# A change to a kernel

A Trainium2 kernel in Tile for eight cores. Each change is traced through the code before it is run; then its result is given, and at the end why.

## The inputs

From the reference program:

~~~python
D_MODEL = 1024
BATCH = 1
SEQ = 2048
DEPTH = 1
MIX_WIDTH = D_MODEL
SSD_WIDTH = MIX_WIDTH // 2
SSD_HEADDIM = 64
SSD_HEADS = SSD_WIDTH // SSD_HEADDIM
SSD_GROUPS = 2
SSD_STATE = 128
SSD_CONV = 5
SSD_CHUNK = 128
RWKV_WIDTH = MIX_WIDTH - SSD_WIDTH
RWKV_HEADSIZE = 64
RWKV_HEADS = RWKV_WIDTH // RWKV_HEADSIZE
DECAY_LORA = 64
ICLR_LORA = 64
GATE_LORA = 128
D_FF = 4 * D_MODEL
ALPHA = float((2 * DEPTH) ** 0.25)
BETA = float((8 * DEPTH) ** -0.25)
LN_EPS = 1e-5
RMS_EPS = 1e-5
GN_EPS = 64e-5
SSD_XBC = SSD_WIDTH + 2 * SSD_GROUPS * SSD_STATE
SSD_COLS = SSD_WIDTH + SSD_XBC + 2 * SSD_HEADS
RWKV_COLS = 3 * RWKV_WIDTH + DECAY_LORA + ICLR_LORA + GATE_LORA
IN_COLS = SSD_COLS + RWKV_COLS
kernel_name = "hymba_ssd_rwkv7_deepnorm_encoder"
_first_inputs = setup_float32
_narrow_inputs = setup_float32
~~~

The reference program's inputs, by name, type and shape, before any split over the cores:

~~~text
x: bfloat16 [1, 2048, 1024]
ln0_g: bfloat16 [1024]
ln0_b: bfloat16 [1024]
w_in: bfloat16 [1, 1024, 3344]
conv_w: bfloat16 [1, 5, 1024]
conv_b: bfloat16 [1, 1024]
dt_bias: bfloat16 [1, 2, 8]
a_log: bfloat16 [1, 2, 8]
d_skip: bfloat16 [1, 8]
ssd_norm_g: bfloat16 [1, 512]
mu_rwkv: bfloat16 [1, 1792]
w0: bfloat16 [1, 2, 512]
w_up: bfloat16 [1, 2, 64, 512]
a0: bfloat16 [1, 2, 512]
a_up: bfloat16 [1, 2, 64, 512]
g_up: bfloat16 [1, 128, 512]
k_k: bfloat16 [1, 512]
k_a: bfloat16 [1, 512]
r_k: bfloat16 [1, 8, 64]
lnx_g: bfloat16 [1, 512]
lnx_b: bfloat16 [1, 512]
w_out: bfloat16 [1, 1024, 1024]
ln1_g: bfloat16 [1, 1024]
ln1_b: bfloat16 [1, 1024]
w_fc: bfloat16 [1, 1024, 4096]
w_proj: bfloat16 [1, 4096, 1024]
ln2_g: bfloat16 [1, 1024]
ln2_b: bfloat16 [1, 1024]
~~~

## The kernel

This version passes the check below. Parts that the changes do not touch are left out, as marked.

~~~python
import numpy as np
import concourse.bass as bass
import concourse.tile as tile
from concourse import mybir
BF = mybir.dt.bfloat16
F32 = mybir.dt.float32
AF = mybir.ActivationFunctionType
ALU = mybir.AluOpType
AX = mybir.AxisListType
CORES = ("core_a", "core_b", "hbm")
GRP = [list(range(8))]
ALPHA = float(2 ** 0.25)
LN_EPS = 1e-5
RMS_EPS = 1e-5
GN_EPS = 64e-5
NEG = -30000.0
LWS = -float(np.exp(-0.5))
def input_shard_spec():
    return {
        "w_up": (None, None, None, CORES),
        "a_up": (None, None, None, CORES),
        "w0": (None, None, CORES),
# ... lines 23 to 31 left out
def dbg(tc, name, ap):
    pass
def _consts():
# ... lines 35 to 46 left out
    def add(name, a):
        nonlocal off
        a = np.broadcast_to(a, (128, a.shape[1])).astype(np.float32)
        cols[name] = (off, a.shape[1])
        parts.append(a)
        off += a.shape[1]
    add("ident", (p == f128).astype(np.float32))
    add("identd", np.concatenate([p == f128 % 64, p == 64 + f128 % 64], 1).astype(np.float32))
    add("mask1", np.concatenate([-strict, -incl], 1))
    add("mask2", np.concatenate([strict, incl], 1))
# ... lines 57 to 60 left out
    add("mneg", np.concatenate([np.where(p <= f128, 0, NEG), np.where(p >= f128, 0, NEG)], 1))
    add("blk", same.astype(np.float32))
    add("i64", i64)
    import ml_dtypes
    return np.concatenate(parts, 1).astype(ml_dtypes.bfloat16), cols
def kernel(tc, ins, outs):
# ... lines 67 to 69 left out
    NCST = cst_np.shape[1]
# ... lines 71 to 77 left out
    P = tc.sbuf_pool(name="persist", bufs=1)
    pp = P.__enter__()
    PS = tc.psum_pool(name="ps", bufs=8)
    ps = PS.__enter__()
    def psum(dtype=F32, n=512):
        return ps.tile([128, n if dtype == F32 else 1024], dtype, tag="b", name="pb")
    state = {"i": 0}
    def evac(out_, in_, eng=None):
        if eng is None:
            state["i"] ^= 1
            eng = "v" if state["i"] else "s"
        if eng == "v":
            nc.vector.tensor_copy(out_, in_)
        else:
            nc.scalar.copy(out_, in_)
    mm = nc.tensor.matmul
    V = nc.vector
    S = nc.scalar
    G = nc.gpsimd
    def bc(ap, shape):
        return ap.to_broadcast(shape)
    cst = pp.tile([128, NCST], BF, name="cst")
    def C(name, a=0, b=None):
        o, n = ccol[name]
        b = n if b is None else b
        return cst[:, o + a:o + b]
    ident = C("ident")
    WQ = tc.sbuf_pool(name="wqa", bufs=1)
    wqa = WQ.__enter__()
    RP = tc.sbuf_pool(name="recv", bufs=1)
    rp = RP.__enter__()
    P1 = tc.sbuf_pool(name="ph1", bufs=1, side="right")
    p1 = P1.__enter__()
    xt = p1.tile([128, 2, 1024], BF, name="xt")
    for j in range(2):
        nc.sync.dma_start(out=xt[:, j, :], in_=x[0, bass.ds(pid * 256 + j * 128, 128), :])
    xh = p1.tile([4, 1024], BF, name="xh")
    nc.sync.dma_start(out=xh[0:2, :], in_=x[0, bass.ds((pid * 256 + 2046) % 2048, 2), :])
    nc.sync.dma_start(out=xh[2:4, :], in_=x[0, bass.ds((pid * 256 + 256) % 2048, 2), :])
    prm = p1.tile([30, 128], BF, name="prm")
    prc = p1.tile([52, 128], BF, name="prc")
    prb = p1.tile([25, 128], BF, name="prb")
    def rows(ap, p=128):
        return ap.rearrange("(k p) -> k p", p=p)
# ... lines 122 to 125 left out
    MS = tc.manual_schedule(engines={mybir.EngineType.Activation})
# ... lines 127 to 136 left out
    edge = p1.tile([128, 2], F32, name="edge")
    nc.sync.dma_start(out=edge[:], in_=edge_dram[bass.ds(pid, 1), :, :].rearrange("o p e -> (o p) e"))
    w_in = ins["w_in"]
    def load_w(name, a, b, split=1):
        t = p1.tile([128, 8, b - a], BF, name=name)
        n = (b - a) // split
        for i in range(split):
            nc.sync.dma_start(out=t[:, :, i * n:i * n + n], in_=w_in[0, :, a + i * n:a + i * n + n].rearrange("(k p) c -> p k c", p=128))
        return t
# ... lines 146 to 151 left out
    wzg = wqa.tile([128, 8, 1024], BF, tag="wq", name="wzg")
    nc.sync.dma_start(out=wzg[:, :, 0:512], in_=w_in[0, :, 0:512].rearrange("(k p) c -> p k c", p=128))
    nc.sync.dma_start(out=wzg[:, :, 512:640], in_=w_in[0, :, 3216:3344].rearrange("(k p) c -> p k c", p=128))
    gup = pp.tile([128, 512], BF, name="gup")
# ... lines 156 to 164 left out
    w0z = pp.tile([128, 128], BF, name="w0z")
    V.memset(w0z[:], 0.0)
    qg(out=w0z[0:1, :], in_=ins["w0"].rearrange("o d k -> o (d k)"))
    wupz = pp.tile([128, 2, 128], BF, name="wupz")
# ... lines 169 to 171 left out
    dtb = p1.tile([128, 16], BF, name="dtb")
    qg(out=dtb[:], in_=ins["dt_bias"].rearrange("o d h -> o (d h)").to_broadcast([128, 16]))
    ab_ = pp.tile([128, 4], BF, name="ab_")
    qg(out=ab_[:, 0:1], in_=ins["d_skip"][0:1, :].to_broadcast([128, 1]))
    qg(out=ab_[:, 1:3], in_=ins["a_log"][0:1, :, 0].to_broadcast([128, 2]))
    lnx = pp.tile([128, 2, 64], BF, name="lnx")
    qg(out=lnx[:, 0, :], in_=ins["lnx_g"][0:1, :].to_broadcast([128, 64]))
    qg(out=lnx[:, 1, :], in_=ins["lnx_b"][0:1, :].to_broadcast([128, 64]))
    epsc = pp.tile([128, 6], F32, name="epsc")
    V.memset(epsc[:, 0:1], LN_EPS)
    V.memset(epsc[:, 1:2], GN_EPS)
    V.memset(epsc[:, 2:3], float(10 * np.log(2.0)))
    V.memset(epsc[:, 3:4], 1.0)
    V.memset(epsc[:, 4:5], LN_EPS / (ALPHA * ALPHA))
    V.memset(epsc[:, 5:6], RMS_EPS)
    def layer_stats(srcs, np_, tagp, pool, neps=0):
        st = pool.tile([128, 2, 6], F32, tag="bst" + tagp, name="bst")
        mv = pool.tile([128, 4], F32, tag="bmv" + tagp, name="bmv")
        for hh in range(2):
            V.bn_stats(st[0:np_, hh, :], srcs[hh])
        V.bn_aggr(mv[0:np_, 0:2], st[0:np_].rearrange("p a b -> p (a b)"))
        S.activation(mv[0:np_, 2:3], mv[0:np_, 1:2], AF.Ln, bias=epsc[0:np_, neps:neps + 1], scale=1.0)
        S.activation(mv[0:np_, 2:3], mv[0:np_, 2:3], AF.Exp, scale=-0.5)
        return mv
    xn = p1.tile([128, 2, 1024], BF, name="xn")
    xnh = p1.tile([4, 1024], BF, name="xnh")
# ... lines 198 to 202 left out
    pf = p1.tile([128, 30], F32, name="pf")
    ppm = psum(BF)
    nc.tensor.transpose(ppm[:, 0:30], prm[:], ident[0:30, 0:30])
    V.tensor_copy(pf[:], ppm[:, 0:30])
    hT = pp.tile([128, 8, 260], BF, name="hT")
    ph = psum(BF)
    for kt in range(8):
        pt = psum(BF)
        for j in range(2):
            nc.tensor.transpose(pt[:, j * 128:j * 128 + 128], xn[:, j, kt * 128:kt * 128 + 128], ident)
        if kt % 2:
            S.activation(hT[:, kt, 2:258], pt[:, 0:256], AF.Identity, bias=pf[:, 8 + kt:9 + kt], scale=pf[:, kt:kt + 1])
        else:
            V.tensor_scalar(hT[:, kt, 2:258], pt[:, 0:256], pf[:, kt:kt + 1], pf[:, 8 + kt:9 + kt], ALU.mult, ALU.add)
    for kt in range(8):
        nc.tensor.transpose(ph[:, kt * 4:kt * 4 + 4], xnh[:, kt * 128:kt * 128 + 128], ident[0:4, 0:4])
    hh_ = p1.tile([128, 8, 4], F32, name="hh_")
    V.tensor_tensor(hh_[:], ph[:, 0:32].rearrange("p (k c) -> p k c", k=8), bc(pf[:, 0:8].unsqueeze(2), [128, 8, 4]), ALU.mult)
# ... lines 221 to 224 left out
    tp = p1.tile([128, 14, 2], BF, name="tp")
    V.tensor_scalar(tp[:, :, 0], pf[:, 16:30], 0.5, None, ALU.mult)
    V.tensor_scalar(tp[:, :, 1], pf[:, 16:30], -1.0, 1.0, ALU.mult, ALU.add)
    pfc = p1.tile([128, 52], F32, name="pfc")
    ppm = psum(BF)
    nc.tensor.transpose(ppm[:, 0:52], prc[:], ident[0:52, 0:52])
    V.tensor_copy(pfc[:], ppm[:, 0:52])
    cwb = p1.tile([128, 40], BF, name="cwb")
    V.tensor_copy(cwb[:], pfc[:, 12:52])
    dgp = p1.tile([128, 6, 2, 128], BF, name="dgp")
    dgrk = p1.tile([128, 8, 2, 256], BF, name="dgrk")
    dg5 = p1.tile([128, 40, 128], BF, name="dg5")
    V.tensor_tensor(dgp[:, 4:6].rearrange("p i s c -> p (i s) c"), bc(ident[:, None, :], [128, 4, 128]),
                    bc(tp[:, 12:14, :].rearrange("p i s -> p (i s)").unsqueeze(2), [128, 4, 128]), ALU.mult)
    for lo in (0, 4, 1, 5, 2, 6, 3, 7):
        V.tensor_tensor(dgrk[:, lo], bc(C("identd")[:, None, :], [128, 2, 256]),
                        bc(tp[:, lo, :].unsqueeze(2), [128, 2, 256]), ALU.mult)
    G.tensor_tensor(dgp[:, 0:4].rearrange("p i s c -> p (i s) c"), bc(ident[:, None, :], [128, 8, 128]),
                    bc(tp[:, 8:12, :].rearrange("p i s -> p (i s)").unsqueeze(2), [128, 8, 128]), ALU.mult)
    for q in range(5):
        G.tensor_tensor(dg5[:, q * 8:q * 8 + 8, :], bc(ident[:, None, :], [128, 8, 128]),
                        bc(cwb[:, q * 8:q * 8 + 8].unsqueeze(2), [128, 8, 128]), ALU.mult)
    NA = 896
    NB = 648
    sA = p1.tile([128, 8, NA], BF, name="sA")
    sB32 = p1.tile([128, 8, NB // 2], F32, name="sB32")
    sB = sB32[:].bitcast(BF)
    RA = rp.tile([128, 8, NA], BF, name="RA")
    RB32 = rp.tile([128, 8, NB // 2], F32, name="RB32")
    RB = RB32[:].bitcast(BF)
    gs = pp.tile([128, 2, 512], BF, name="gs")
    zs = pp.tile([128, 2, 512], BF, name="zs")
    up = tc.sbuf_pool(name="up", bufs=4, side="right")
    upp = up.__enter__()
    def proj(w, c0, eng=None):
        pq = psum()
        for kt in range(8):
            mm(pq[:, 0:260], w[:, kt, c0:c0 + 128], hT[:, kt, :], start=kt == 0, stop=kt == 7)
        u = upp.tile([128, 260], BF, tag="u", name="u")
        evac(u[:], pq[:, 0:260], eng)
        return u
    def nsum(u, pool=None):
        sm = (pool or upp).tile([128, 256], BF, tag="nb", name="nb")
        V.tensor_tensor(sm[:], u[:, 1:257], u[:, 3:259], ALU.add)
        return sm
    def fir3(po, u, sm, dg, a=0, b=128, t0=0, t1=256):
        mm(po, dg[:, 1, a:b], u[:, 2 + t0:2 + t1], start=True, stop=False)
        mm(po, dg[:, 0, a:b], sm[:, t0:t1], start=False, stop=True)
    def fir5(po, u, i, a=0, b=128, t0=0, t1=256):
        for j in range(5):
            mm(po, dg5[:, j * 8 + i, a:b], u[:, j + t0:j + t1], start=j == 0, stop=j == 4)
    S.preload_act_table_set("silu_and_others")
    def a2a(dst, src):
        with tc.collective(replica_groups=GRP, shared_outs=[dst[:]], sems=1) as cc:
            (recv,) = cc.sems
            inc = cc.remote_dma_broadcast_einops(dst[:], src, remote_sem=recv, rearrange="R p S f -> S p R f")
            cc.wait_inc(recv, inc, acquire=[dst[:]])
    def f_rk(i, o, hp, en):
        def f(u):
            po = psum()
            sm = nsum(u)
            for e in range(2):
                fir3(po[:, e * 256:e * 256 + 256], u, sm, dgrk[:, i], e * 128, e * 128 + 128)
            evac(sA[:, 2 * hp:2 * hp + 2, o:o + 256], po[:].rearrange("p (e t) -> p e t", e=2), en)
        return f
    wat = p1.tile([128, 256], BF, name="wat")
    def f_wa(u):
        po = psum()
        fir3(po[:, 0:256], u, nsum(u), dgp[:, 4])
        V.tensor_copy(wat[64:128, :], po[64:128, 0:256])
        S.activation(wat[0:64, :], po[0:64, 0:256], AF.Tanh)
        V.tensor_copy(sA[:, :, 512:768], bc(wat[:, None, :], [128, 8, 256]))
    def f_v(hp):
        def f(u):
            po = psum()
            sm = nsum(u)
            for e in range(2):
                for t in range(2):
                    fir3(po[t * 64:t * 64 + 64, e * 128:e * 128 + 128], u, sm, dgp[:, hp], e * 64, e * 64 + 64, t * 128, t * 128 + 128)
            evac(sA[:, 2 * hp:2 * hp + 2, 768:896], po[:, 0:256].rearrange("p (e t) -> p e t", e=2), "v")
            if hp == 3:
                a2a(RA, sA[:])
        return f
    def f_x(hp):
        def f(u):
            po = psum()
            for e in range(2):
                for t in range(2):
                    fir5(po[t * 64:t * 64 + 64, e * 128:e * 128 + 128], u, hp, e * 64, e * 64 + 64, t * 128, t * 128 + 128)
            for e in range(2):
                h = 2 * hp + e
                S.activation(sB[:, h, 0:128], po[:, e * 128:e * 128 + 128], AF.Silu, bias=pfc[:, h:h + 1])
        return f
    def f_bc(i):
        def f(u):
            po = psum()
            fir5(po[:, 0:256], u, 4 + i)
            g_, o_ = i % 2, 128 + (i // 2) * 256
            bct = upp.tile([128, 256], BF, tag="bct", name="bct")
            S.activation(bct[:], po[:, 0:256], AF.Silu, bias=pfc[:, 8 + i:9 + i])
            V.tensor_copy(sB[:, g_ * 4:g_ * 4 + 4, o_:o_ + 256], bc(bct[:, None, :], [128, 4, 256]))
            if i == 3:
                a2a(RB32, sB32[:])
        return f
    def f_dt():
        pd = psum()
        for j in range(2):
            for kt in range(8):
                mm(pd[:, j * 16:j * 16 + 16], hT[:, kt, 2 + j * 128:130 + j * 128], w_xb[:, kt, 1024:1040], start=kt == 0, stop=kt == 7)
        dtu = p1.tile([128, 2, 16], F32, name="dtu")
        V.tensor_tensor(dtu[:], pd[:, 0:32].rearrange("p (j c) -> p j c", j=2), bc(dtb[:, None, :], [128, 2, 16]), ALU.add)
        V.tensor_copy(sB32[:, :, 320:324].rearrange("p h (j d) -> p h j d", j=2), dtu[:].rearrange("p j (d h) -> p h j d", d=2))
    dgg = pp.tile([128, 2, 128], BF, name="dgg")
# ... lines 338 to 346 left out
        jobs.append((w_xb, hp * 128, "v", f_x(hp)))
    for i in range(4):
        jobs.append((w_xb, 512 + i * 128, "v", f_bc(i)))
    pend = []
    for n_, (w, c0, en, f) in enumerate(jobs):
        if n_ == 17:
            f_dt()
        pend.append((proj(w, c0, en), f))
        if len(pend) > 2:
            u, f = pend.pop(0)
            f(u)
    for u, f in pend:
        f(u)
    pfb = pp.tile([128, 25], F32, name="pfb")
    ppm = psum(BF)
    nc.tensor.transpose(ppm[:, 0:25], prb[:], ident[0:25, 0:25])
    V.tensor_copy(pfb[:], ppm[:, 0:25])
    rkb = pp.tile([128, 1], BF, name="rkb")
    V.tensor_copy(rkb[:], pfb[:, 24:25])
    ka1 = pp.tile([128, 1], F32, name="ka1")
    V.tensor_scalar(ka1[:], pfb[:, 23:24], -1.0, 1.0, ALU.mult, ALU.add)
    nsg = pp.tile([128, 4], F32, name="nsg")
    V.tensor_scalar(nsg[:], pfb[:, 16:20], 1.0 / ALPHA, None, ALU.mult)
    sig_all = rp.tile([128, 4, 512], BF, name="sig_all")
    a_all = rp.tile([128, 4, 512], BF, name="a_all")
    for g in range(4):
        pw = psum()
        mm(pw[:].rearrange("p (i c) -> p i c", i=4), C("ones"), bc(w0z[:, None, :], [128, 4, 128]), start=True, stop=False)
        for i in range(4):
            tt = g * 4 + i
            mm(pw[:, i * 128:i * 128 + 128], RA[:, tt // 2, 512 + (tt % 2) * 128:640 + (tt % 2) * 128], wupz[:, 0, :], start=False, stop=i == 3)
        S.activation(sig_all[:, g, :], pw[:], AF.Sigmoid)
        pa = psum()
        mm(pa[:], wupz[:, 1, :], RA[:, 2 * g:2 * g + 2, 512:768], start=True, stop=True)
        S.activation(a_all[:, g, :], pa[:], AF.Sigmoid, bias=pfb[:, 21:22])
    S.preload_act_table_set("natural_log_exp_and_others")
    MS.__exit__(None, None, None)
    up.__exit__(None, None, None)
    P1.__exit__(None, None, None)
    dbg(tc, "RA", RA)
    dbg(tc, "RB", RB32)
    dbg(tc, "zs", zs)
    dbg(tc, "gs", gs)
    def fc_src(q):
        return ins["w_fc"][0, :, q * 1024:q * 1024 + 1024].rearrange("(k p) c -> p k c", p=128)
    def pj_src(q):
        return ins["w_proj"][0, q * 1024:q * 1024 + 1024, :].rearrange("(k p) c -> p k c", p=128)
    def wload(pool, name, src, after=None):
        t = pool.tile([128, 8, 1024], BF, tag="wq", name=name)
        if after is not None:
            V.tensor_copy(t[0:1, 0, 0:1], after)
        nc.sync.dma_start(out=t[:], in_=src)
        return t
    M2 = tc.sbuf_pool(name="mix", bufs=1, side="right")
    m2 = M2.__enter__()
    T2 = tc.sbuf_pool(name="tmp", bufs=1, side="right")
    t2 = T2.__enter__()
    H = [slice(0, 64), slice(64, 128)]
    def c8(ap):
        return ap.rearrange("p (c t) -> p c t", c=8)
    def c4(ap):
        return ap.rearrange("p r (c t) -> p r c t", c=4)
    def q4(ap):
        return ap.rearrange("p (r c) t -> p r c t", r=2)
    def q2(ap):
        return ap.rearrange("p (r t) -> p r t", r=2)
    Vt = m2.tile([128, 16, 64], BF, name="Vt")
    pt = psum(BF)
    for r in range(8):
        nc.tensor.transpose(pt[:, r * 128:r * 128 + 128], RA[:, r, 768:896], ident)
    V.tensor_copy(Vt[:].rearrange("p i v -> p (i v)"), pt[:])
    Vd = m2.tile([128, 32, 64], BF, name="Vd")
    for hf in range(2):
        for c2 in range(2):
            pv = psum()
            mm(pv[:], C("identd", c2 * 128, c2 * 128 + 128), Vt[:, hf * 8:hf * 8 + 8, :], start=True, stop=True)
            evac(Vd[:].rearrange("p (i e) v -> p i e v", e=2)[:, hf * 8:hf * 8 + 8, c2, :], c8(pv[:]))
    AT = m2.tile([128, 32, 64], BF, name="AT")
    Mst = m2.tile([128, 32, 64], BF, name="Mst")
    Qst = m2.tile([128, 32, 64], BF, name="Qst")
    Zst = m2.tile([128, 32, 64], BF, name="Zst")
    Yp = m2.tile([128, 16, 64], F32, name="Yp")
    Dst = m2.tile([128, 32], F32, name="Dst")
    bon = m2.tile([128, 16], F32, name="bon")
    V.memset(Zst[:, 0, :], 0.0)
    gsr = m2.tile([128, 256], BF, name="gsr")
    def zgate():
        pq = psum()
        for kt in range(8):
            mm(pq[:, 0:260], wzg[:, kt, 512:640], hT[:, kt, :], start=kt == 0, stop=kt == 7)
        u = m2.tile([128, 260], BF, name="ug")
        evac(u[:], pq[:, 0:260], "s")
        yield
        po = psum()
        fir3(po[:, 0:256], u, nsum(u, m2), dgg)
        evac(gsr[:], po[:, 0:256], "s")
        yield
        for j in range(2):
            pz = psum()
            for kt in range(8):
                mm(pz[:], hT[:, kt, 2 + j * 128:130 + j * 128], wzg[:, kt, 0:512], start=kt == 0, stop=kt == 7)
            evac(zs[:, j, :], pz[:], "s")
            yield
    GR = {}
    def T(name, shape=(128, 512), dt=BF, bufs=2):
        return t2.tile(list(shape), dt, tag=name, name=name, bufs=bufs)
    EP = [m2.tile([128, 8, 68], BF, name="Ep%d" % i) for i in range(2)]
    for t in EP:
        V.memset(t[:, :, 1:67:65], 1.0)
    def prologue(g):
        n_ep = {0: 0, 3: 1, 1: 0, 2: 1}[g]
        cs = slice(g * 8, g * 8 + 8)
        R2 = RA[:, 2 * g:2 * g + 2, 0:256]
        K2 = RA[:, 2 * g:2 * g + 2, 256:512]
        pcum = psum()
        for i in range(4):
            for d in range(2):
                mm(pcum[d * 64:d * 64 + 64, i * 128:i * 128 + 128], sig_all[:, g, i * 128 + d * 64:i * 128 + d * 64 + 64],
                   C("trib", d * 128, d * 128 + 128), start=True, stop=True)
        K2k = T("K2k")
        V.tensor_scalar(q2(K2k[:]), K2, pfb[:, 22:23], None, ALU.mult)
        yield
        sq = T("sq", bufs=1)
        S.activation(sq[:], K2k[:], AF.Square)
        pss = psum()
        mm(pss[:], C("blk"), sq[:], start=True, stop=True)
        Ep = EP[n_ep]
        S.activation(Ep[:, :, 2:66], c8(pcum[:]), AF.Exp, scale=LWS)
        En = T("En")
        S.activation(En[:], pcum[:], AF.Exp, scale=-LWS)
        S.activation(Dst[0:64, cs], c8(pcum[0:64, :])[:, :, 63], AF.Exp, scale=LWS)
        S.activation(Dst[64:128, 24 - 8 * g:32 - 8 * g][:, ::-1], c8(pcum[64:128, :])[:, :, 0], AF.Exp, scale=LWS)
        ssf = T("ssf", dt=F32, bufs=1)
        V.tensor_scalar(ssf[:], pss[:], 1e-24, None, ALU.max)
        S.activation(ssf[:], ssf[:], AF.Ln, scale=float(2 ** 20))
        rn = T("rn")
        S.activation(rn[:], ssf[:], AF.Exp, bias=epsc[:, 2:3], scale=-0.5)
        yield
        kd = T("kd", bufs=1)
        V.tensor_scalar(kd[:], a_all[:, g, :], pfb[:, 23:24], ka1[:], ALU.mult, ALU.add)
        V.tensor_tensor(q2(kd[:]), q2(kd[:]), K2, ALU.mult)
        kp = T("kp", (128, 8, 64), bufs=4)
        V.tensor_tensor(kp[:], c8(kd[:]), c8(En[:]), ALU.mult)
        PR = T("PR", (128, 8, 2, 64), bufs=4)
        V.tensor_tensor(q4(PR[:, :, 1, :]), c4(R2), q4(Ep[:, :, 2:66]), ALU.mult)
        KK = T("KK")
        V.tensor_tensor(KK[:], K2k[:], rn[:], ALU.mult)
        V.tensor_tensor(PR[0:64, :, 0, :], c8(KK[0:64, :]), Ep[0:64, :, 1:65], ALU.mult)
        V.tensor_tensor(PR[64:128, :, 0, :], c8(KK[64:128, :]), Ep[64:128, :, 3:67], ALU.mult)
        bb = T("bb")
        V.tensor_tensor(bb[:], KK[:], a_all[:, g, :], ALU.mult)
        qT = T("qT", (128, 8, 64), bufs=4)
        GR[g] = (kp, PR, qT)
        V.tensor_tensor(qT[:], c8(bb[:]), c8(En[:]), ALU.mult)
        bm = T("bm", bufs=1)
        V.tensor_tensor(q2(bm[:]), R2, q2(kd[:]), ALU.mult)
        pbo = psum()
        for i in range(4):
            mm(pbo[:, i:i + 1], bm[:, i * 128:i * 128 + 128], rkb[:], start=True, stop=True)
        V.tensor_copy(bon[:, g * 4:g * 4 + 4], pbo[:, 0:4])
        pass
        yield
    def group(g):
        cs = slice(g * 8, g * 8 + 8)
        kp, PR, qT = GR[g]
        G1 = T("G1", (128, 8, 128), bufs=2)
        G2 = T("G2", (128, 8, 128), bufs=2)
        for hb in range(2):
            for (dst, lt, mk) in ((G1, qT, "mask1"), (G2, kp, "mask2")):
                pk = psum()
                for c in range(4):
                    for sl in H:
                        mm(pk[sl, c * 128:c * 128 + 128], lt[sl, hb * 4 + c, :], PR[sl, hb * 4 + c, :, :], start=True, stop=True)
                V.tensor_tensor(dst[:, hb * 4:hb * 4 + 4, :], pk[:].rearrange("p (c t) -> p c t", c=4), bc(C(mk)[:, None, :], [128, 4, 128]), ALU.mult)
                yield
        MT = T("MT", (128, 8, 64), bufs=4)
        pt = psum(BF)
        for c in range(8):
            for sl in H:
                nc.tensor.transpose(pt[sl, c * 64:c * 64 + 64], G1[sl, c, 0:64], C("i64")[sl, :])
        evac(MT[:], c8(pt[:, 0:512]), "s")
        TT = T("TT", (128, 8, 64), bufs=4)
        V.tensor_tensor(TT[:], G1[:, :, 0:64], bc(C("i64")[:, None, :], [128, 8, 64]), ALU.add)
        yield
        X = T("X", (128, 8, 128), bufs=2)
        kht = T("kht", (128, 8, 64), bufs=2)
        nqt = T("nqt", (128, 8, 64), bufs=2)
        def side(k):
            if k < 3:
                src = (kp[:], qT[:], PR[:, :, 0, :])[k]
                pt = psum(BF)
                for c in range(8):
                    for sl in H:
                        nc.tensor.transpose(pt[sl, c * 64:c * 64 + 64], src[sl, c, :], C("i64")[sl, :])
                if k == 0:
                    evac(kht[:], c8(pt[:, 0:512]), "s")
                elif k == 1:
                    S.activation(nqt[:], c8(pt[:, 0:512]), AF.Copy, scale=-1.0)
                else:
                    evac(X[:, :, 0:64], c8(pt[:, 0:512]), "s")
            elif k == 3:
                pk = psum()
                for c in range(8):
                    for sl in H:
                        mm(pk[sl, c * 64:c * 64 + 64], G2[sl, c, 0:64], Vd[sl, g * 8 + c, :], start=True, stop=True)
                evac(X[:, :, 64:128], c8(pk[:]), "s")
        Mv = G1[:, :, 0:64]
        for lvl in range(5):
# ... lines 555 to 559 left out
            MTn = T("MT", (128, 8, 64), bufs=4)
            evac(MTn[:], c8(pmt[:]), "s")
            if not last:
                pm = psum()
                for c in range(8):
                    for sl in H:
                        mm(pm[sl, c * 64:c * 64 + 64], MT[sl, c, :], Mv[sl, c, :], start=True, stop=True)
                Mn = T("Mn", (128, 8, 64), bufs=4)
                evac(Mn[:], c8(pm[:]), "s" if g in (0, 1) else "v")
            yield
            side(lvl)
            yield
            ptt = psum()
            for c in range(8):
                for sl in H:
                    mm(ptt[sl, c * 64:c * 64 + 64], MTn[sl, c, :], TT[sl, c, :], start=True, stop=True)
            TTn = T("TT", (128, 8, 64), bufs=4)
            V.tensor_tensor(TTn[:], c8(ptt[:]), TT[:], ALU.add)
            TT, MT = TTn, MTn
            if not last:
                Mv = Mn[:]
            yield
        WU = T("WU", (128, 8, 128), bufs=2)
        for hb in range(2):
            pk = psum()
            for c in range(4):
                for sl in H:
                    mm(pk[sl, c * 128:c * 128 + 128], TT[sl, hb * 4 + c, :], X[sl, hb * 4 + c, :], start=True, stop=True)
            evac(WU[:, hb * 4:hb * 4 + 4, :], pk[:].rearrange("p (c t) -> p c t", c=4), "sv"[hb])
            yield
        pm = psum()
        for c in range(8):
            for sl in H:
                mm(pm[sl, c * 64:c * 64 + 64], WU[sl, c, 0:64], nqt[sl, c, :], start=True, stop=True)
        evac(Mst[:, cs, :], c8(pm[:]), "s")
        yield
        pq = psum()
        for c in range(8):
            for sl in H:
                mm(pq[sl, c * 64:c * 64 + 64], kht[sl, c, :], Vd[sl, g * 8 + c, :], start=True, stop=False)
                mm(pq[sl, c * 64:c * 64 + 64], nqt[sl, c, :], WU[sl, c, 64:128], start=False, stop=True)
        evac(Qst[:, cs, :], c8(pq[:]), "s")
        yield
        pat = psum()
        for c in range(8):
            for sl in H:
                mm(pat[sl, c * 64:c * 64 + 64], WU[sl, c, 0:64], G1[sl, c, 64:128], start=True, stop=True)
        V.tensor_tensor(AT[:, cs, :], c8(pat[:]), PR[:, :, 1, :], ALU.add)
        yield
        py = psum()
        for c in range(8):
            c2, i = c % 2, c // 2
            o = py[c2 * 64:c2 * 64 + 64, i * 64:i * 64 + 64]
            mm(o, G2[:, c, 64:128], Vd[:, g * 8 + c, :], start=True, stop=False)
            mm(o, G1[:, c, 64:128], WU[:, c, 64:128], start=False, stop=True)
        evac(Yp[:, g * 4:g * 4 + 4, :], py[:, 0:256].rearrange("p (i v) -> p i v", i=4), "s")
        yield
    def chain(i0, i1):
        for i in range(i0, i1):
            pz = psum()
            for sl, c in ((H[0], i), (H[1], 31 - i)):
                mm(pz[sl, 0:64], C("i64")[sl, :], Qst[sl, c, :], start=True, stop=i == 0)
            if i:
                for sl, c in ((H[0], i), (H[1], 31 - i)):
                    mm(pz[sl, 0:64], C("i64")[sl, :], Zst[sl, i, :], start=False, stop=False)
                    mm(pz[sl, 0:64], Mst[sl, c, :], Zst[sl, i, :], start=False, stop=True)
            V.tensor_scalar(Zst[:, i + 1, :], pz[:, 0:64], Dst[:, i:i + 1], None, ALU.mult)
            yield
    T3 = tc.sbuf_pool(name="ssd", bufs=1, side="right")
    t3 = T3.__enter__()
    def ssd():
        dtu = t3.tile([128, 16, 2], F32, name="dtuh")
        V.tensor_copy(dtu[:].rearrange("p (r j) d -> p r (j d)", r=8), RB32[:, :, 320:324])
        dta = t3.tile([128, 16, 2], F32, name="dta")
        V.scalar_tensor_tensor(dta[:], dtu[:], -1.0, dtu[:], ALU.mult, ALU.min)
        S.activation(dta[:], dta[:], AF.Exp)
        S.activation(dta[:], dta[:], AF.Ln, bias=epsc[:, 3:4])
        dt = t3.tile([128, 16, 2], F32, name="dt")
        V.scalar_tensor_tensor(dt[:], dtu[:], 0.0, dta[:], ALU.max, ALU.add)
        Ae = t3.tile([128, 2], F32, name="Ae")
        S.activation(Ae[:], ab_[:, 1:3], AF.Exp)
        av = t3.tile([128, 16, 2], F32, name="av")
        V.tensor_tensor(av[:], dt[:], bc(Ae[:, None, :], [128, 16, 2]), ALU.mult)
        ab = t3.tile([128, 2, 16], BF, name="ab")
        V.tensor_scalar(ab[:].rearrange("p d c -> p c d"), av[:], -1.0, None, ALU.mult)
        nab = t3.tile([128, 2, 16], BF, name="nab")
        V.tensor_scalar(nab[:], ab[:], -1.0, None, ALU.mult)
        pcs = psum()
        for d in range(2):
            mm(pcs[:, d * 16:d * 16 + 16], C("tri", d * 128, d * 128 + 128), ab[:, d, :], start=True, stop=True)
            mm(pcs[:, 32 + d * 16:48 + d * 16], C("tris", d * 128, d * 128 + 128), ab[:, d, :], start=True, stop=True)
            mm(pcs[:, 64 + d * 16:80 + d * 16], C("ones"), ab[:, d, :], start=True, stop=True)
        ex = t3.tile([128, 3, 2, 16], F32, name="ex")
        S.activation(ex[:], pcs[:, 0:96].rearrange("p (a d c) -> p a d c", a=3, d=2), AF.Exp)
        yield
        Bt = t3.tile([128, 16, 128], BF, name="Bt")
        for half in range(2):
            pt = psum(BF)
            for i in range(8):
                tt = half * 8 + i
                nc.tensor.transpose(pt[:, i * 128:i * 128 + 128], RB[:, tt // 2, 128 + (tt % 2) * 128:256 + (tt % 2) * 128], ident)
            evac(Bt[:, half * 8:half * 8 + 8, :], pt[:].rearrange("p (i c) -> p i c", i=8))
        yield
        xs = t3.tile([128, 16, 64], BF, name="xs")
        pt = psum(BF)
        for r in range(8):
            nc.tensor.transpose(pt[:, r * 128:r * 128 + 128], RB[:, r, 0:128], ident)
        evac(xs[:].rearrange("p i v -> p (i v)"), pt[:], "s")
        yield
        xdt = t3.tile([128, 2, 16, 64], BF, name="xdt")
        xst = t3.tile([128, 16, 2, 64], BF, name="xst")
        for d in range(2):
            G.tensor_tensor(xdt[:, d], xs[:], bc(dt[:, :, d:d + 1], [128, 16, 64]), ALU.mult)
            G.tensor_tensor(xst[:, :, d, :], xdt[:, d], bc(ex[:, 1, d, :].unsqueeze(2), [128, 16, 64]), ALU.mult)
        for _ in range(10):
            yield
        stt_ = t3.tile([128, 16, 128], BF, name="stt_")
        for q in range(4):
            pk = psum()
            for i in range(4):
                c = q * 4 + i
                mm(pk[:, i * 128:i * 128 + 128], Bt[:, c, :], xst[:, c, :, :], start=True, stop=True)
            evac(stt_[:, q * 4:q * 4 + 4, :], pk[:].rearrange("p (i c) -> p i c", i=4), "s")
        yield
        Sin = t3.tile([128, 16, 128], BF, name="Sin")
        G.memset(Sin[:, 0, 0:64], 0.0)
        G.memset(Sin[:, 15, 64:128], 0.0)
        for i in range(15):
            sg_ = t3.tile([128, 2, 64], F32, tag="sg_", name="sg_", bufs=2)
            for d, c, cn in ((0, i, i + 1), (1, 15 - i, 14 - i)):
                sl = slice(d * 64, d * 64 + 64)
                G.tensor_scalar(sg_[:, d, :], Sin[:, c, sl], ex[:, 2, d, c:c + 1], None, ALU.mult)
                G.tensor_tensor(Sin[:, cn, sl], sg_[:, d, :], stt_[:, c, sl], ALU.add)
            if i % 5 == 4:
                yield
        dsk = t3.tile([128, 128], BF, name="dsk")
        V.tensor_scalar(dsk[:], ident, ab_[:, 0:1], None, ALU.mult)
        for q in range(4):
            psc = psum()
            for i in range(4):
                c = q * 4 + i
                rr, o = c // 2, (c % 2) * 128
                mm(psc[:, i * 128:i * 128 + 128], RB[:, rr, 128 + o:256 + o], RB[:, rr, 384 + o:512 + o], start=True, stop=True)
            Sc = t3.tile([128, 4, 128], BF, tag="Sc", name="Sc", bufs=2)
            evac(Sc[:], psc[:].rearrange("p (i c) -> p i c", i=4), "s")
            Wd = []
            for d in range(2):
                pdf = psum()
                tri = C("tri", d * 128, d * 128 + 128)
                for i in range(4):
# ... lines 710 to 712 left out
                    mm(o, tri, bc(nab[:, d, c:c + 1], [128, 128]), start=False, stop=False)
                    mm(o, ident, C("mneg", d * 128, d * 128 + 128), start=False, stop=True)
                Ed = t3.tile([128, 4, 128], BF, tag="Ed%d" % d, name="Ed", bufs=2)
                S.activation(Ed[:], pdf[:].rearrange("p (i c) -> p i c", i=4), AF.Exp)
# ... lines 717 to 722 left out
            for i in range(4):
# ... lines 724 to 728 left out
                mm(oo, dsk[:], xs[:, c, :], start=False, stop=True)
                mm(pof[:, i * 128:i * 128 + 128], RB[:, rr, 384 + o:512 + o], Sin[:, c, :], start=True, stop=True)
            tmp = t3.tile([128, 4, 2, 64], F32, tag="f2", name="tmpo", bufs=3)
            V.tensor_tensor(tmp[:], pof[:].rearrange("p (i d v) -> p i d v", i=4, d=2),
                            bc(ex[:, 0, :, q * 4:q * 4 + 4].rearrange("p d c -> p c d").unsqueeze(3), [128, 4, 2, 64]), ALU.mult)
            t_ = t3.tile([128, 4, 64], F32, tag="tmpq", name="tmpq")
            G.tensor_tensor(t_[:], tmp[:, :, 0, :], tmp[:, :, 1, :], ALU.add)
            V.tensor_tensor(YS[:, q * 4:q * 4 + 4, 0:64], pyd[:, 0:256].rearrange("p (i v) -> p i v", i=4), t_[:], ALU.add)
            yield
    def weave(*gens):
        live = [[g, n] for g, n in gens]
        while live:
            for it in list(live):
                for _ in range(it[1]):
                    try:
                        next(it[0])
                    except StopIteration:
                        live.remove(it)
                        break
    def seq(*gens):
        for g in gens:
            yield from g
    def limit(gen, n):
        for _ in range(n):
            try:
                next(gen)
            except StopIteration:
                return
            yield
    Zc = RA[:].rearrange("p r c -> p (r c)")[:, 0:2048].rearrange("p (c v) -> p c v", v=64)
    YS = RA[:].rearrange("p r c -> p (r c)")[:, 2048:4096].rearrange("p (c v) -> p c v", v=128)
    bvb = t3.tile([128, 16, 64], BF, name="bvb")
    st1 = t3.tile([128, 5, 16], F32, name="st1")
    def pieces(ap, k, b=4):
        v = ap.rearrange("p (a b) v -> p a b v", b=b)
        return v[:, 1:3] if k == 0 else v[:, 0:4:3]
    def output(k):
        a0, astep = (1, 1) if k == 0 else (0, 3)
        if k == 0:
            G.tensor_tensor(bvb[:], Vt[:], bc(bon[:].unsqueeze(2), [128, 16, 64]), ALU.mult)
            G.tensor_tensor(bvb[:], bvb[:], bc(lnx[:, 1:2, :], [128, 16, 64]), ALU.add)
        for a in (a0, a0 + astep):
# ... lines 771 to 774 left out
        py = psum()
        for n_, a in enumerate((a0, a0 + astep)):
            for c in range(8):
                c2, i = c % 2, n_ * 4 + c // 2
                mm(py[c2 * 64:c2 * 64 + 64, i * 64:i * 64 + 64], AT[:, a * 8 + c, :], Zc[:, a * 8 + c, :], start=True, stop=True)
        def s4(q):
            return st1[:, q, :].rearrange("p (a b) -> p a b", b=4)[:, a0:a0 + astep + 1:astep]
        def b4(q):
            return bc(s4(q).unsqueeze(3), [128, 2, 4, 64])
        Yr = t3.tile([128, 2, 4, 64], F32, tag="f2", name="Yr", bufs=3)
        V.tensor_tensor(Yr[:], py[:].rearrange("p (a b v) -> p a b v", a=2, b=4), pieces(Yp[:], k), ALU.add)
        V.tensor_reduce(s4(0), Yr[:], AX.X, ALU.add)
        V.tensor_scalar(s4(0), s4(0), 1.0 / 64, None, ALU.mult)
        yc = t3.tile([128, 2, 4, 64], BF, tag="yc", name="yc", bufs=2)
        V.tensor_tensor(yc[:], Yr[:], b4(0), ALU.subtract)
        yield
        ysq = t3.tile([128, 2, 4, 64], F32, tag="f2", name="ysq", bufs=3)
        S.activation(ysq[:], yc[:], AF.Square)
        V.tensor_reduce(s4(1), ysq[:], AX.X, ALU.add)
        S.activation(s4(2), s4(1), AF.Ln, bias=epsc[:, 1:2], scale=1.0 / 64)
        S.activation(s4(3), s4(2), AF.Exp, scale=-0.5)
        yield
        V.tensor_tensor(yc[:], yc[:], b4(3), ALU.mult)
        V.tensor_tensor(yc[:], yc[:], bc(lnx[:, 0:1, None, :], [128, 2, 4, 64]), ALU.mult)
        V.tensor_tensor(pieces(YS, k)[:, :, :, 64:128], yc[:], pieces(bvb[:], k), ALU.add)
        yield
    ssd_gen = ssd()
    weave((prologue(0), 1), (prologue(3), 1))
    weave((group(0), 1), (group(3), 1), (seq(limit(ssd_gen, 15), prologue(1), prologue(2), zgate()), 1))
    wout = wload(wqa, "wout", ins["w_out"][0, :, :].rearrange("(k p) c -> p k c", p=128), RA[0:1, 0, 0:1])
    weave((group(1), 1), (group(2), 1), (chain(0, 8), 1), (limit(ssd_gen, 8), 1))
    weave((chain(8, 24), 1), (ssd_gen, 1))
    MS = tc.manual_schedule(engines={mybir.EngineType.Activation})
    MS.__enter__()
    weave((chain(24, 31), 1), (output(0), 1))
    weave((output(1), 1))
    S.preload_act_table_set("sigmoid_and_others")
    sgg = m2.tile([128, 256], BF, name="sgg")
    zsg = m2.tile([128, 2, 512], BF, name="zsg")
    S.activation(sgg[:], gsr[:], AF.Sigmoid)
    S.activation(zsg[:], zs[:], AF.Sigmoid)
    S.preload_act_table_set("natural_log_exp_and_others")
    MS.__exit__(None, None, None)
    YR = pp.tile([128, 8, 256], BF, name="YR")
    with tc.collective(replica_groups=GRP, shared_outs=[YR[:]], sems=1) as cc:
        (recv,) = cc.sems
        inc = cc.remote_dma_broadcast_einops(YR[:], YS.rearrange("p (s j) c -> p s (j c)", s=8), remote_sem=recv, rearrange="R p S f -> S p R f")
        cc.wait_inc(recv, inc, acquire=[YR[:]])
    for j in range(2):
        pg = psum()
        mm(pg[:], sgg[:, j * 128:j * 128 + 128], gup[:], start=True, stop=True)
        V.tensor_copy(gs[:, j, :], pg[:])
        V.tensor_tensor(zs[:, j, :], zs[:, j, :], zsg[:, j, :], ALU.mult)
    T3.__exit__(None, None, None)
# ... lines 829 to 831 left out
    MP = tc.sbuf_pool(name="mlp", bufs=1, side="right")
    ml = MP.__enter__()
    WQB = tc.sbuf_pool(name="wqb", bufs=7, side="right")
    wqb = WQB.__enter__()
    ln2 = ml.tile([128, 2, 1024], BF, name="ln2")
# ... lines 837 to 843 left out
    yT = ml.tile([128, 8, 256], BF, name="yT")
    yz = ml.tile([128, 2, 1024], BF, tag="yz", name="yz")
    rs = ml.tile([128, 3, 4], F32, name="rs")
    junk = ml.tile([128, 256], BF, name="junk")
    for j in range(2):
        V.tensor_tensor(yz[:, j, 0:512].rearrange("p (h c) -> p h c", h=8), yv[:, j, :, 0:64], zs[:, j, :].rearrange("p (h c) -> p h c", h=8), ALU.mult)
        for gg in range(2):
            S.activation(junk[:], yz[:, j, gg * 256:gg * 256 + 256], AF.Square, accum_out=rs[:, 0, j * 2 + gg:j * 2 + gg + 1])
        V.tensor_tensor(yz[:, j, 512:1024].rearrange("p (h c) -> p h c", h=8), yv[:, j, :, 64:128], gs[:, j, :].rearrange("p (h c) -> p h c", h=8), ALU.mult)
    S.activation(rs[:, 1, :], rs[:, 0, :], AF.Ln, bias=epsc[:, 5:6], scale=1.0 / 256)
    S.activation(rs[:, 2, :], rs[:, 1, :], AF.Exp, scale=-0.5)
    for kt in range(4, 8):
        pt = psum(BF)
        for j in range(2):
            nc.tensor.transpose(pt[:, j * 128:j * 128 + 128], yz[:, j, kt * 128:kt * 128 + 128], ident)
        V.tensor_scalar(yT[:, kt, :], pt[:, 0:256], 1.0 / ALPHA, None, ALU.mult)
    for j in range(2):
# ... lines 861 to 863 left out
    for kt in range(4):
        pt = psum(BF)
        for j in range(2):
            nc.tensor.transpose(pt[:, j * 128:j * 128 + 128], yz[:, j, kt * 128:kt * 128 + 128], ident)
        S.activation(yT[:, kt, :], pt[:, 0:256], AF.Copy, scale=nsg[:, kt:kt + 1])
    def resid(po, src, hf, j, off):
        for k in range(4):
            mm(po[:, k * 128:k * 128 + 128], src[:, hf * 4 + k, off + j * 128:off + j * 128 + 128], ident, start=k == 0, stop=False)
    def normalise(dst, po, mv):
        V.tensor_scalar(mv[:, 3:4], mv[:, 0:1], mv[:, 2:3], -1.0, ALU.mult, ALU.mult)
        V.tensor_scalar(dst[:, 0:512], po[0][:], mv[:, 0:1], mv[:, 2:3], ALU.subtract, ALU.mult)
        S.activation(dst[:, 512:1024], po[1][:], AF.Identity, bias=mv[:, 3:4], scale=mv[:, 2:3])
    x1n = ml.tile([128, 2, 1024], BF, name="x1n")
    h1T = ml.tile([128, 8, 256], BF, name="h1T")
    for j in range(2):
        pos = []
        for hf in range(2):
            po = psum()
            resid(po, hT, hf, j, 2)
            for n_, kt in enumerate((4, 5, 6, 7, 0, 1, 2, 3)):
                mm(po[:], yT[:, kt, j * 128:j * 128 + 128], wout[:, kt, hf * 512:hf * 512 + 512], start=False, stop=n_ == 7)
            pos.append(po)
        mv = layer_stats([pos[0][:], pos[1][:]], 128, "m%d" % j, ml, 4)
        normalise(x1n[:, j, :], pos, mv)
    for kt in range(8):
        pt = psum(BF)
        for j in range(2):
            nc.tensor.transpose(pt[:, j * 128:j * 128 + 128], x1n[:, j, kt * 128:kt * 128 + 128], ident)
        if kt % 2:
            S.activation(h1T[:, kt, :], pt[:, 0:256], AF.Identity, bias=pfb[:, 8 + kt:9 + kt], scale=pfb[:, kt:kt + 1])
        else:
            V.tensor_scalar(h1T[:, kt, :], pt[:, 0:256], pfb[:, kt:kt + 1], pfb[:, 8 + kt:9 + kt], ALU.mult, ALU.add)
    dbg(tc, "h1T", h1T)
    wpj.append(wload(wqa, "wpj3", pj_src(3)))
    r2 = ml.tile([128, 32, 256], BF, name="r2")
    for f in range(16):
# ... lines 900 to 904 left out
        rl = ml.tile([128, 512], BF, tag="rl", name="rl", bufs=3)
        S.activation(rl[:], po[:], AF.Relu, scale=float(ALPHA ** -0.5))
        V.tensor_tensor(r2[:, f * 2:f * 2 + 2, :].rearrange("p a b -> p (a b)"), rl[:], rl[:], ALU.mult)
    o2 = ml.tile([128, 2, 1024], BF, name="o2")
    for j in range(2):
        pos = []
        for hf in range(2):
            po = psum()
            resid(po, h1T, hf, j, 0)
            for ff in range(32):
                mm(po[:], r2[:, ff, j * 128:j * 128 + 128], wpj[ff // 8][:, ff % 8, hf * 512:hf * 512 + 512], start=False, stop=ff == 31)
            pos.append(po)
        mv = layer_stats([pos[0][:], pos[1][:]], 128, "n%d" % j, ml, 4)
        normalise(o2[:, j, :], pos, mv)
        for hf in range(2):
            hs = slice(hf * 512, hf * 512 + 512)
            V.tensor_tensor(o2[:, j, hs], o2[:, j, hs], ln2[:, 0, hs], ALU.mult)
            V.tensor_tensor(o2[:, j, hs], o2[:, j, hs], ln2[:, 1, hs], ALU.add)
        OG = wqb.tile([128, 8, 1024], BF, tag="wq", name="OG%d" % j)
# ... lines 924 to 934 left out
~~~

## The check

Each version is built for the chip and then run in the instruction-level simulator with its race detector on. The run must end, and the outputs must be finite and agree with the reference within bounds. A version can fail by a data race, a semaphore race, a deadlock, NaN or inf, wrong values, a read of memory that it has not written, or a refusal by the build. The simulator fills memory that was never written with NaN and refuses most reads of bytes that still belong to an earlier tile. Tile gives a tile its slot at its first write; tiles of one tag take their slots in the order in which the code first writes them, while other ready work may be reordered; a deadlock over slots is found when the kernel is built.

## Change 1, to the kernel above

~~~diff
--- before.py
+++ after.py
@@ -369,7 +369,16 @@
     V.tensor_scalar(nsg[:], pfb[:, 16:20], 1.0 / ALPHA, None, ALU.mult)
     sig_all = rp.tile([128, 4, 512], BF, name="sig_all")
     a_all = rp.tile([128, 4, 512], BF, name="a_all")
+    K2k_all = rp.tile([128, 4, 512], BF, name="K2k_all")
+    ss_all = rp.tile([128, 4, 512], BF, name="ss_all")
     for g in range(4):
+        V.tensor_scalar(K2k_all[:, g, :].rearrange("p (r t) -> p r t", r=2), RA[:, 2 * g:2 * g + 2, 256:512], pfb[:, 22:23], None, ALU.mult)
+        sq = upp.tile([128, 512], BF, tag="sq", name="sq", bufs=2)
+        S.activation(sq[:], K2k_all[:, g, :], AF.Square)
+        pss = psum()
+        mm(pss[:], C("blk"), sq[:], start=True, stop=True)
+        V.tensor_scalar(ss_all[:, g, :], pss[:], 1e-24, None, ALU.max)
+    for g in (0, 3, 1, 2):
         pw = psum()
         mm(pw[:].rearrange("p (i c) -> p i c", i=4), C("ones"), bc(w0z[:, None, :], [128, 4, 128]), start=True, stop=False)
         for i in range(4):
@@ -411,16 +420,19 @@
     def q2(ap):
         return ap.rearrange("p (r t) -> p r t", r=2)
     Vt = m2.tile([128, 16, 64], BF, name="Vt")
-    pt = psum(BF)
-    for r in range(8):
-        nc.tensor.transpose(pt[:, r * 128:r * 128 + 128], RA[:, r, 768:896], ident)
-    V.tensor_copy(Vt[:].rearrange("p i v -> p (i v)"), pt[:])
     Vd = m2.tile([128, 32, 64], BF, name="Vd")
-    for hf in range(2):
-        for c2 in range(2):
-            pv = psum()
-            mm(pv[:], C("identd", c2 * 128, c2 * 128 + 128), Vt[:, hf * 8:hf * 8 + 8, :], start=True, stop=True)
-            evac(Vd[:].rearrange("p (i e) v -> p i e v", e=2)[:, hf * 8:hf * 8 + 8, c2, :], c8(pv[:]))
+    def vprep():
+        pt = psum(BF)
+        for r in range(8):
+            nc.tensor.transpose(pt[:, r * 128:r * 128 + 128], RA[:, r, 768:896], ident)
+        V.tensor_copy(Vt[:].rearrange("p i v -> p (i v)"), pt[:])
+        yield
+        for hf in range(2):
+            for c2 in range(2):
+                pv = psum()
+                mm(pv[:], C("identd", c2 * 128, c2 * 128 + 128), Vt[:, hf * 8:hf * 8 + 8, :], start=True, stop=True)
+                evac(Vd[:].rearrange("p (i e) v -> p i e v", e=2)[:, hf * 8:hf * 8 + 8, c2, :], c8(pv[:]))
+                yield
     AT = m2.tile([128, 32, 64], BF, name="AT")
     Mst = m2.tile([128, 32, 64], BF, name="Mst")
     Qst = m2.tile([128, 32, 64], BF, name="Qst")
@@ -463,13 +475,6 @@
             for d in range(2):
                 mm(pcum[d * 64:d * 64 + 64, i * 128:i * 128 + 128], sig_all[:, g, i * 128 + d * 64:i * 128 + d * 64 + 64],
                    C("trib", d * 128, d * 128 + 128), start=True, stop=True)
-        K2k = T("K2k")
-        V.tensor_scalar(q2(K2k[:]), K2, pfb[:, 22:23], None, ALU.mult)
-        yield
-        sq = T("sq", bufs=1)
-        S.activation(sq[:], K2k[:], AF.Square)
-        pss = psum()
-        mm(pss[:], C("blk"), sq[:], start=True, stop=True)
         Ep = EP[n_ep]
         S.activation(Ep[:, :, 2:66], c8(pcum[:]), AF.Exp, scale=LWS)
         En = T("En")
@@ -477,27 +482,32 @@
         S.activation(Dst[0:64, cs], c8(pcum[0:64, :])[:, :, 63], AF.Exp, scale=LWS)
         S.activation(Dst[64:128, 24 - 8 * g:32 - 8 * g][:, ::-1], c8(pcum[64:128, :])[:, :, 0], AF.Exp, scale=LWS)
         ssf = T("ssf", dt=F32, bufs=1)
-        V.tensor_scalar(ssf[:], pss[:], 1e-24, None, ALU.max)
-        S.activation(ssf[:], ssf[:], AF.Ln, scale=float(2 ** 20))
+        S.activation(ssf[:], ss_all[:, g, :], AF.Ln, scale=float(2 ** 20))
         rn = T("rn")
         S.activation(rn[:], ssf[:], AF.Exp, bias=epsc[:, 2:3], scale=-0.5)
         yield
         kd = T("kd", bufs=1)
         V.tensor_scalar(kd[:], a_all[:, g, :], pfb[:, 23:24], ka1[:], ALU.mult, ALU.add)
         V.tensor_tensor(q2(kd[:]), q2(kd[:]), K2, ALU.mult)
+        yield
         kp = T("kp", (128, 8, 64), bufs=4)
         V.tensor_tensor(kp[:], c8(kd[:]), c8(En[:]), ALU.mult)
+        yield
         PR = T("PR", (128, 8, 2, 64), bufs=4)
         V.tensor_tensor(q4(PR[:, :, 1, :]), c4(R2), q4(Ep[:, :, 2:66]), ALU.mult)
+        yield
         KK = T("KK")
-        V.tensor_tensor(KK[:], K2k[:], rn[:], ALU.mult)
+        V.tensor_tensor(KK[:], K2k_all[:, g, :], rn[:], ALU.mult)
         V.tensor_tensor(PR[0:64, :, 0, :], c8(KK[0:64, :]), Ep[0:64, :, 1:65], ALU.mult)
         V.tensor_tensor(PR[64:128, :, 0, :], c8(KK[64:128, :]), Ep[64:128, :, 3:67], ALU.mult)
+        yield
         bb = T("bb")
         V.tensor_tensor(bb[:], KK[:], a_all[:, g, :], ALU.mult)
+        yield
         qT = T("qT", (128, 8, 64), bufs=4)
         GR[g] = (kp, PR, qT)
         V.tensor_tensor(qT[:], c8(bb[:]), c8(En[:]), ALU.mult)
+        yield
         bm = T("bm", bufs=1)
         V.tensor_tensor(q2(bm[:]), R2, q2(kd[:]), ALU.mult)
         pbo = psum()
@@ -585,7 +595,7 @@
             for c in range(4):
                 for sl in H:
                     mm(pk[sl, c * 128:c * 128 + 128], TT[sl, hb * 4 + c, :], X[sl, hb * 4 + c, :], start=True, stop=True)
-            evac(WU[:, hb * 4:hb * 4 + 4, :], pk[:].rearrange("p (c t) -> p c t", c=4), "sv"[hb])
+            evac(WU[:, hb * 4:hb * 4 + 4, :], pk[:].rearrange("p (c t) -> p c t", c=4), "s")
             yield
         pm = psum()
         for c in range(8):
@@ -800,7 +810,7 @@
         yield
     ssd_gen = ssd()
     weave((prologue(0), 1), (prologue(3), 1))
-    weave((group(0), 1), (group(3), 1), (seq(limit(ssd_gen, 15), prologue(1), prologue(2), zgate()), 1))
+    weave((group(0), 1), (group(3), 1), (seq(vprep(), prologue(1), prologue(2), zgate()), 1), (limit(ssd_gen, 15), 1))
     wout = wload(wqa, "wout", ins["w_out"][0, :, :].rearrange("(k p) c -> p k c", p=128), RA[0:1, 0, 0:1])
     weave((group(1), 1), (group(2), 1), (chain(0, 8), 1), (limit(ssd_gen, 8), 1))
     weave((chain(8, 24), 1), (ssd_gen, 1))
~~~

### Trace

1. Hunks in order.
 - After `a_all`: new `K2k_all` and `ss_all`, each [128, 4, 512] bf16 in `rp`; tag `sq` in `upp` with bufs=2; four `pss` PSUM tiles. The sigmoid loop now runs 0, 3, 1, 2.
 - `Vt`/`Vd` filling becomes the generator `vprep`, with five yields.
 - In `prologue`, `K2k`, `sq` and `pss` go, and so does the yield after `K2k`.
 - `ssf` is now the `Ln` of `ss_all[:, g, :]`. KK reads `K2k_all`. Six yields are added, between uses of `kd`, `En`, `rn`, `Ep`, `KK` and `bb`.
 - Both `WU` evacuations go to ScalarE.
 - The first group weave has `vprep` in front of the prologues, and `limit(ssd_gen, 15)` becomes a fourth member.

2. New loop, operands. For g=0 the input `RA[:, 0:2, 256:512]` is [128, 2, 256], and the output view of 512 elements with r=2 is [128, 2, 256]. For g=3 the input is `RA[:, 6:8, ...]`, the last pair. `pfb[:, 22:23]` is written by `V.tensor_copy(pfb[:], ppm[:, 0:25])` above the loop. RA arrives through `cc.wait_inc(recv, inc, acquire=[RA[:]])`, traced in `f_v(3)` before this. `pss` is 512 fp32, one full bank, with start=True. VectorE reads one PSUM input and writes bf16 to SBUF, which is legal. The bf16 narrow-write rule of the Trainium skill's PSUM page concerns writes into PSUM only.

3. Do these instructions block the manually ordered Activation queue? It sees Square 0 to 3, then the sigmoids. Square 2 needs the first `sq` slot, freed by the `blk` matmul of g=0, which needs only Square 0. `pss` is freed by the VectorE max. No later Activation instruction feeds either. `upp` closes only after the loop, at `up.__exit__`. No cycle here.

4. Values. `ss_all` rounds a sum of squares to bf16, about 2^-9 relative. The reciprocal root halves that, and `rn` is already bf16. 1e-24 lies in bf16's range. `K2k_all` has the old `K2k`'s dtype. The scale 2^20 and the bias 10 ln 2 still cancel: -0.5 * 20 ln 2 + 10 ln 2 = 0. The sigmoid loop writes disjoint `g` slices, so its order changes no value.

5. Is `Vd` written before its first read is traced? `group` reads it first in `side(3)`. Its resumes: 1-4 for G1/G2, 5 for MT/TT, then three per level (the visible yields), so `side(3)` runs in resume 16. `vprep` fills `Vt` in resume 1 and the four `Vd` pieces in resumes 2 to 5. Pieces (hf, c2) cover i 0:8 and 8:16 with e 0 and 1: all 32. The writer comes eleven rounds ahead. `Vt` is next read by `output(0)`, long after. RA columns 768:896 are read in round 1, before `YS` or `Zc` writes.

6. `kd` has bufs=1, and prologues 0 and 3 are woven. Resume 2 writes `kd` of group 0, then `kd` of group 3. But group 0 still reads its `kd` in resume 3 (`kp`) and in the last one (`bm`). Does this deadlock? The group 3 write waits for release by `bm` of group 0. That `bm` needs R2, its own `kd` and the `bm` slot, where it is first. `kp`, `PR`, `KK`, `bb`, `qT` of group 0 are each first of their tag in this weave. No PSUM tile is first written between the two `kd` writes and group 0's `pbo`: `pcum` of both came in resume 1. VectorE is not under manual scheduling here, so ready group 0 work passes the blocked write. Group 3's `kd` then proceeds. The release dependency also closes the overwrite question.

7. Other tags over the new yields. `En`, `rn`, `KK` and `bb` have two slots for two live prologues. `ssf` (bufs=1) is written and last read before the first yield. `kp`, `PR`, `qT` have four slots for four groups. `EP[0]` serves groups 0 then 1, `EP[1]` serves 3 then 2; prologues 1 and 2 start after 0 and 3 are fully traced, so their writes wait on the readers. `kd`, `bm` of 1 and 2 are sequential under `seq`.

8. Do prologues 1 and 2 end before `group(1)` reads `GR`? Eight yields each; `weave` loops until every generator stops, so yes. `zgate` also ends there, before `wout` takes the `wq` slot from `wzg`.

9. `limit(ssd_gen, 15)` still stops after fifteen yields: three, ten, one for `stt_`, one at i=4 of `Sin`. The `YS` writes in the q loop come later, so RA is not overwritten while prologues 1 and 2 are untraced. RB reads are unaffected. Each woven PSUM tile is evacuated within its own resume; the old `pss` is gone. `WU` on ScalarE from PSUM to SBUF is legal.

10. Space in the mix phase, the tight one. The growth is 8192 in `rp`, less 3072 in `t2` (`K2k` 2048, `sq` 1024). `pp`: about 19168, taking `cst` as 1984 columns (partly unseen). `wqa` 16384. `rp`: 14336 + 10368 + 16384 = 41088. `m2`: about 33120. `t2`: 28672 for the prologue and 28672 for the group. `t3`: about 42592 printed. The total is 209696 against about 208 KiB, leaving about 3296. Lines 717-722 are left out, and extra `Wd` tiles there could matter. The per-d tags `Ed%d` with bufs=2 fit an in-place product, but that is not shown.

11. Phase 1 adds 8192 + 2048 (`sq`); weights of 43264, `sA`, `sB32`, the diagonals and the rest of `p1` come to about 104 KB, the total to about 190 KB, well inside. The MLP phase with seven 16384 slots leaves no room even for the old `rp`, so that pool must close in lines 829-831, and its growth does not reach there.

12. Weighing. The riskiest new access is the one-slot `kd` shared by two woven prologues; it closes by the release after group 0's `bm`, which waits on nothing of group 3. What remains is the narrow, partly unseen space sum. The forecast is a pass, with a build refusal over space as the main alternative.

Verdict before the run: it passes the check (chance of passing: 77 in 100).

### Result

The version was refused by the build.

~~~text
ValueError: Not enough space for pool "ssd" with 41.59375 kb per partition, max_allocated=0 in MemoryType.SB. There was 40.65625 kb per partition left
Pool allocated at kernel.py:720
~~~

## Trying a fix

The message says that pool `ssd` needs 41.59375 kb per partition and only 40.65625 kb is left: 0.9375 kb, or 960 bytes, short. The 42592 bytes of step 10 for `t3` are exactly 41.59375 kb, so the error lies in the other pools. In `t2` the group's tags G1, G2, MT, TT, X, Mn and WU take 4096 each, `kht` and `nqt` 2048 each: 32768, where step 10 has 28672. The change sets the refusal off: `K2k_all` and `ss_all` add 8192 to `rp`, and only 3072 leaves `t2`. A repair has to free at least 960 bytes, live beside `ssd` or in `ssd` itself. `bb` holds two 1024-byte slots though its only reader is the `qT` product; one slot suffices and leaves precision and hoisting as they are.

~~~diff
--- before.py
+++ after.py
@@ -502,5 +502,5 @@
         V.tensor_tensor(PR[64:128, :, 0, :], c8(KK[64:128, :]), Ep[64:128, :, 3:67], ALU.mult)
         yield
-        bb = T("bb")
+        bb = T("bb", bufs=1)
         V.tensor_tensor(bb[:], KK[:], a_all[:, g, :], ALU.mult)
         yield
~~~

One slot fewer frees 1024 bytes, so 41.65625 kb is left for 41.59375, a margin of 64 bytes. The new risk is a slot wait: group 3's `bb` waits for group 0's `qT` product, which needs only group 0's `bb` and `En` and its own free `qT` slot, so no cycle forms. The refusal may still hide a fault in the one-slot `kd` across the new yields, or in the values; both look sound. Chance of passing: 84 in 100.

The patched version passed the check.

The run confirms that one `bb` slot frees enough for "ssd"; the patched version was not run on a chip. The patch cures the fault and keeps every line of the change. What it gives up is freedom of order: group 3's `bb` now waits for group 0's `qT` product. `KK`, last read by the `bb` product, is a like place to save 1024 bytes. The pass does not place the 160 bytes that the printed tags leave open.

## Why change 1 failed

The rule is the build's space check: all pools open at one time have to fit in a partition together, whatever the lifetimes of the single tiles inside them. `rp` stays open through the mix phase, so a tile moved there from `t2` occupies its bytes until `rp` closes. Before the change 46752 bytes were left for the 42592 of "ssd", and that spare of 4160 protected these lines. The net growth of 5120 exceeds it.

On a chip. The build refuses this version, so no program exists and nothing reaches a chip.

The trace in hindsight. Step 10 went wrong: its 28672 for the group's tags is 4096 short, which is what `kht` and `nqt` take together. With them its own figures give 19168 + 16384 + 41088 + 33120 + 28672 + 32768 = 171200 for the other pools. Adding 42592 gives 213792, above about 208 KiB by about 800. The printed lines do not place the remaining 160 bytes of the shortage, and the conclusion does not need them.

The step's figure for "ssd" is exact, and its growth of 8192 less 3072 is right. The claimed room of 3296 bytes came only from the short sum, and the pass rested on it. The step then looked to unseen `Wd` tiles for the risk, while "ssd" holds no more than the printed 42592. Step 6, on the one-slot `kd` shared by two woven prologues, holds: the patched version keeps that sharing, adds the same kind for `bb`, and builds and passes.

To carry over. When a change adds bytes to any pool that is open at the tightest point, for instance by moving temporaries into a longer-lived pool, and the space left is a few KiB, list every tag of every open pool with its `bufs` times its bytes and add the list twice, since 4096 dropped bytes, here two tags of 2048, decide the result.
